# Prompt stick-breaking attention rewritten as a telescoped sum over value differences, with the mask added on the PE and Q/K operands laid out by DMA

A Trainium2 kernel in Tile, reviewed for correctness before it was run.

## The reference

~~~python
import jax, jax.numpy as jnp
from jax import lax
import numpy as np
D_MODEL = 1024
BATCH = 1
SEQ = 512
DEPTH = 1
DEC_BATCH = 1
DEC_SEQ = 32
PAST_LEN = 128
CHUNK = 64
N_HEADS = 16
HEAD_DIM = D_MODEL // N_HEADS
ATT_DIM = N_HEADS * HEAD_DIM
CONV_DIM = D_MODEL
CONV_GROUPS = 16
CONV_WIDTH = 3
D_FF = ((8 * D_MODEL // 3 + 255) // 256) * 256
Q_BLOCK = 128
N_MOD = 6
EPS = 1e-6
SPLITS = [ATT_DIM, 2 * ATT_DIM, 3 * ATT_DIM,
          3 * ATT_DIM + CONV_DIM, 3 * ATT_DIM + 2 * CONV_DIM, 3 * ATT_DIM + 3 * CONV_DIM,
          3 * ATT_DIM + 3 * CONV_DIM + D_MODEL]
IN_DIM = 3 * ATT_DIM + 3 * CONV_DIM + 2 * D_MODEL
kernel_name = "hybrid_stickbreak_shortconv_convffn_step"
def rms_norm(x, gain):
    x32 = x.astype(jnp.float32)
    y = x32 * lax.rsqrt(jnp.mean(x32 * x32, axis=-1, keepdims=True) + EPS)
    return (y * gain.astype(jnp.float32)).astype(x.dtype)
def modulate(xn, shift, scale):
    return xn * (1 + scale[:, None, :]) + shift[:, None, :]
def causal_dwconv(u, prev, w, b):
    t = u.shape[1]
    u_pad = jnp.concatenate([prev.astype(u.dtype), u], axis=1)
    y = sum((w[i] * u_pad[:, i:i + t] for i in range(CONV_WIDTH)), b)
    return y, u_pad[:, u_pad.shape[1] - (CONV_WIDTH - 1):]
def stick_breaking(q, k, v, q_pos, k_pos):
    z = jnp.einsum("bqhd,bkhd->bhqk", q.astype(jnp.float32), k.astype(jnp.float32)) * (HEAD_DIM ** -0.5)
    mask = k_pos[None, :] < q_pos[:, None]
    log_keep = jnp.where(mask, jax.nn.log_sigmoid(-z), 0.0)
    suffix = lax.cumsum(log_keep, axis=3, reverse=True) - log_keep
    a = jnp.where(mask, jnp.exp(jax.nn.log_sigmoid(z) + suffix), 0.0)
    o = jnp.einsum("bhqk,bkhd->bqhd", a, v.astype(jnp.float32))
    return o.astype(v.dtype)
def stick_breaking_blocked(q, k, v):
    b, t, h, d = q.shape
    nb = t // Q_BLOCK
    qb = q.reshape(b, nb, Q_BLOCK, h, d).transpose(1, 0, 2, 3, 4)
    pb = jnp.arange(t).reshape(nb, Q_BLOCK)
    k_pos = jnp.arange(t)
    ob = lax.map(lambda a: stick_breaking(a[0], k, v, a[1], k_pos), (qb, pb))
    return ob.transpose(1, 0, 2, 3, 4).reshape(b, t, h, d)
def trunk_layer(x, c, past_k, past_v, conv_prev, ffn_prev,
                w_ada, b_ada, g_norm1, w_in, w_conv, b_conv, w_branch_a, w_branch_b, w_out,
                g_norm2, w_up, w_fconv, b_fconv, w_down):
    bsz, t, _ = x.shape
    mod = jax.nn.silu(c) @ w_ada + b_ada
    shift1, scale1, gate1, shift2, scale2, gate2 = jnp.split(mod, N_MOD, axis=-1)
    h = modulate(rms_norm(x, g_norm1), shift1, scale1)
    q, k, v, b_gate, c_gate, u_in, g_a, g_b = jnp.split(h @ w_in, SPLITS, axis=-1)
    q = q.reshape(bsz, t, N_HEADS, HEAD_DIM)
    k = k.reshape(bsz, t, N_HEADS, HEAD_DIM)
    v = v.reshape(bsz, t, N_HEADS, HEAD_DIM)
    if past_k is None:
        o_a = stick_breaking_blocked(q, k, v)
    else:
        p = past_k.shape[1]
        k_all = jnp.concatenate([past_k.astype(k.dtype), k], axis=1)
        v_all = jnp.concatenate([past_v.astype(v.dtype), v], axis=1)
        o_a = stick_breaking(q, k_all, v_all, p + jnp.arange(t), jnp.arange(p + t))
    conv_out, new_conv = causal_dwconv(c_gate * u_in, conv_prev, w_conv, b_conv)
    o_b = b_gate * conv_out
    merged = (jax.nn.sigmoid(g_a) * (o_a.reshape(bsz, t, ATT_DIM) @ w_branch_a)
              + jax.nn.sigmoid(g_b) * (o_b @ w_branch_b))
    x = x + gate1[:, None, :] * (merged @ w_out)
    h2 = modulate(rms_norm(x, g_norm2), shift2, scale2)
    up, gate = jnp.split(h2 @ w_up, 2, axis=-1)
    up_c, new_ffn = causal_dwconv(up, ffn_prev, w_fconv, b_fconv)
    x = x + gate2[:, None, :] * ((jax.nn.silu(up_c) * gate) @ w_down)
    return x, k, v, new_conv, new_ffn
def setup_inputs(seed: int = 0) -> dict:
    key = jax.random.key(seed)
    ks = iter(jax.random.split(key, 32))
    f32 = jnp.float32
    def nrm(shape, scale=1.0):
        return jax.random.normal(next(ks), shape, f32) * scale
    def gain(shape):
        return 1.0 + nrm(shape, 0.02)
    return {
        "x_prompt": nrm((BATCH, SEQ, D_MODEL)),
        "x_sample": nrm((DEC_BATCH, DEC_SEQ, D_MODEL)),
        "cache_k": nrm((DEPTH, DEC_BATCH, PAST_LEN, N_HEADS, HEAD_DIM)),
        "cache_v": nrm((DEPTH, DEC_BATCH, PAST_LEN, N_HEADS, HEAD_DIM)),
        "state_conv": nrm((DEPTH, DEC_BATCH, CONV_WIDTH - 1, CONV_DIM)),
        "state_ffn_conv": nrm((DEPTH, DEC_BATCH, CONV_WIDTH - 1, D_FF)),
        "c_prompt": nrm((BATCH, D_MODEL)),
        "c_sample": nrm((DEC_BATCH, D_MODEL)),
        "w_ada": nrm((DEPTH, D_MODEL, N_MOD * D_MODEL), 0.5 * D_MODEL ** -0.5),
        "b_ada": nrm((DEPTH, N_MOD * D_MODEL), 0.01),
        "g_norm1": gain((DEPTH, D_MODEL)),
        "w_in": nrm((DEPTH, D_MODEL, IN_DIM), D_MODEL ** -0.5),
        "w_conv": nrm((DEPTH, CONV_WIDTH, CONV_DIM), CONV_WIDTH ** -0.5),
        "b_conv": nrm((DEPTH, CONV_DIM), 0.01),
        "w_branch_a": nrm((DEPTH, ATT_DIM, D_MODEL), ATT_DIM ** -0.5),
        "w_branch_b": nrm((DEPTH, CONV_DIM, D_MODEL), CONV_DIM ** -0.5),
        "w_out": nrm((DEPTH, D_MODEL, D_MODEL), D_MODEL ** -0.5),
        "g_norm2": gain((DEPTH, D_MODEL)),
        "w_up": nrm((DEPTH, D_MODEL, 2 * D_FF), D_MODEL ** -0.5),
        "w_fconv": nrm((DEPTH, CONV_WIDTH, D_FF), CONV_WIDTH ** -0.5),
        "b_fconv": nrm((DEPTH, D_FF), 0.01),
        "w_down": nrm((DEPTH, D_FF, D_MODEL), D_FF ** -0.5),
        "g_final": gain((D_MODEL,)),
    }
def reference(x_prompt, x_sample, cache_k, cache_v, state_conv, state_ffn_conv, c_prompt, c_sample,
              w_ada, b_ada, g_norm1, w_in, w_conv, b_conv, w_branch_a, w_branch_b, w_out,
              g_norm2, w_up, w_fconv, b_fconv, w_down, g_final):
    bp = x_prompt.shape[0]
    xp, xs = x_prompt, x_sample
    kp, vp, cp, fp, ks_, vs_, cs_, fs_ = [], [], [], [], [], [], [], []
    for l in range(DEPTH):
        lw = (w_ada[l], b_ada[l], g_norm1[l], w_in[l], w_conv[l], b_conv[l], w_branch_a[l],
              w_branch_b[l], w_out[l], g_norm2[l], w_up[l], w_fconv[l], b_fconv[l], w_down[l])
        zero_conv = jnp.zeros((bp, CONV_WIDTH - 1, CONV_DIM), xp.dtype)
        zero_ffn = jnp.zeros((bp, CONV_WIDTH - 1, D_FF), xp.dtype)
        xp, k1, v1, c1, f1 = trunk_layer(xp, c_prompt, None, None, zero_conv, zero_ffn, *lw)
        xs, k2, v2, c2, f2 = trunk_layer(xs, c_sample, cache_k[l], cache_v[l], state_conv[l],
                                         state_ffn_conv[l], *lw)
        kp.append(k1); vp.append(v1); cp.append(c1); fp.append(f1)
        ks_.append(k2); vs_.append(v2); cs_.append(c2); fs_.append(f2)
    y_prompt = rms_norm(xp, g_final)
    y_sample = rms_norm(xs, g_final)
    return (y_prompt, y_sample,
            jnp.stack(kp), jnp.stack(vp), jnp.stack(cp), jnp.stack(fp),
            jnp.stack(ks_), jnp.stack(vs_), jnp.stack(cs_), jnp.stack(fs_))
_drawn_inputs = setup_inputs
def setup_inputs(seed=0):
    import zlib
    import numpy as np
    out = dict(_drawn_inputs(seed))
    spreads = {}
    factors = {'cache_k': 4.923,
     'b_ada': 3.113,
     'b_conv': 24.455,
     'g_norm2': 2.865,
     'b_fconv': 8.0,
     'g_final': 7.831}
    for name, (base, spread) in spreads.items():
        noise = np.random.default_rng([zlib.crc32(name.encode()), seed]).standard_normal(out[name].shape)
        drawn = base * np.exp(spread * noise) if base else spread * noise
        out[name] = __import__('jax').numpy.asarray(drawn.astype(out[name].dtype))
    for name, factor in factors.items():
        out[name] = (out[name] * factor).astype(out[name].dtype)
    return out
~~~

## The kernel before

This version passed the check below.

~~~python
from collections import deque
from contextlib import ExitStack
import numpy as np
import concourse.bacc as bacc
import concourse.bass as bass
import concourse.tile as tile
from concourse import mybir
from concourse.bass_utils import run_bass_kernel_spmd
from concourse.masks import make_identity
F32 = mybir.dt.float32
F32R = mybir.dt.float32r
AF = mybir.ActivationFunctionType
ALU = mybir.AluOpType
PSUM = bass.MemoryType.PSUM
P = 128
D = 1024
KD = D // P
SEQ = 512
DS = 32
T = SEQ + DS
H = 16
HD = 64
NP = H // 2
PAST = 128
DFF = 2816
KF = DFF // P
CW = 3
EPS = 1e-6
NB = SEQ // P
HP = SEQ // 2
HS = DS // 2
HT = HP + HS
VEC = {}
_n = 0
for _name, _w in (("g1", KD), ("g2", KD), ("gf", KD), ("bada", 6 * KD), ("wc", CW * KD), ("bc", KD),
                  ("wf", CW * KF), ("bf", KF), ("ct", 2 * KD), ("sc", 2 * KD), ("sf", 2 * KF)):
    VEC[_name] = (_n, _w)
    _n += _w
NVEC = _n
def build(tc, a):
    nc = tc.nc
    ctx = ExitStack()
    with ctx:
        cp = ctx.enter_context(tc.tile_pool(name="const", bufs=1))
        wp = ctx.enter_context(tc.tile_pool(name="weights", bufs=1))
        hp = ctx.enter_context(tc.tile_pool(name="hp", bufs=1))
        ident = cp.tile([P, P], F32, name="ident")
        make_identity(nc, ident)
        ones = cp.tile([P, P], F32, name="ones")
        nc.gpsimd.memset(ones, 1.0)
        zero = cp.tile([P, 1], F32, name="zero")
        nc.gpsimd.memset(zero, 0.0)
        eps = cp.tile([P, 1], F32, name="eps")
        nc.gpsimd.memset(eps, EPS)
        vec = cp.tile([P, NVEC], F32, name="vec")
        newc = cp.tile([P, KD, 4], F32, name="newc")
        newf = cp.tile([P, KF, 4], F32, name="newf")
        def V(name, i=0, n=1):
            s, _ = VEC[name]
            return vec[:, s + i:s + i + n]
        def two(t):
            return t.rearrange("p (a c) -> p a c", a=2)
        def parts(t):
            return t[:, :, 0:HP], t[:, :, HP:HT]
        def inorder(t):
            return two(t[:, 0:SEQ]), two(t[:, SEQ:T])
        def split(hi, lo, x, eng=nc.vector):
            nc.scalar.copy(hi, x)
            eng.tensor_tensor(lo, x, hi.bitcast(F32), ALU.subtract)
        def load_w(src, nk=KD, pool=wp, hl_bufs=2, lo=nc.vector):
            raw = wp.tile([P, KD, P], F32, tag="raw", bufs=4, name="raw")
            nc.sync.dma_start(raw[:, :nk], src)
            wh = pool.tile([P, KD, P], F32R, tag="wh", bufs=hl_bufs, name="wh")
            wl = pool.tile([P, KD, P], F32R, tag="wl", bufs=hl_bufs, name="wl")
            nc.scalar.copy(wh[:, :nk], raw[:, :nk])
            lo.tensor_tensor(wl[:, :nk], raw[:, :nk], wh[:, :nk].bitcast(F32), ALU.subtract)
            return wh, wl
        HALF = ((0, HT), (HT, T))
        def mm3_steps(ps, wh, wl, xh, xl, k0=0, nk=KD, first=True, last=True, cols=HALF):
            for k in range(nk):
                for w, xs in ((wh, (xh, xl)), (wl, (xh,))):
                    for n, x in enumerate(xs):
                        s = first and k == 0 and w is wh and n == 0
                        e = last and k == nk - 1 and w is wl
                        for i, (c0, c1) in enumerate(cols):
                            nc.tensor.matmul(ps[:, i, 0:c1 - c0], w[:, k], x[:, k0 + k, c0:c1], start=s, stop=e)
                yield
        def mm3(*args, **kw):
            for _ in mm3_steps(*args, **kw):
                pass
        acc_pools = deque()
        def acc():
            acc_pools.rotate(-1)
            return acc_pools[-1].tile([P, 2, 512], F32, tag="mm", name="ps")[:, :, 0:HT]
        def proj(w, x):
            if not isinstance(w, tuple):
                w = load_w(w)
            ps = acc()
            mm3(ps, *w, *x)
            return ps
        def steps(src, post, lo):
            w = src if isinstance(src, tuple) else load_w(src, lo=lo)
            ps = acc()
            yield from mm3_steps(ps, *w, *x)
            post(ps)
        queue = deque()
        def task(post, j, w, lo=nc.vector):
            queue.append(steps(w, lambda ps: post(j, ps), lo))
        def fill(n):
            while n and queue:
                try:
                    next(queue[0])
                    n -= 1
                except StopIteration:
                    queue.popleft()
        def after(inst, earlier):
            tc.add_manual_dep(inst.ins, earlier.ins.name,
                              mybir.DependencyInfo(mybir.DependencyClass.NoSync, mybir.DependencyReason.DATA))
        def log_tables(earlier):
            t = nc.scalar.add_instruction(mybir.InstLoadActFuncSet(
                name=nc.get_next_instruction_name(), act_func_set_id=6, engine=mybir.EngineType.Activation,
                ins=[], outs=[]))
            after(t, earlier)
            return t
        def rstd_of(pool, ss_ps, y, tables):
            v = pool.tile(list(y.shape), F32, tag="nv", bufs=1, name="nv")
            t = pool.tile(list(y.shape), F32, tag="nt", bufs=1, name="nt")
            after(nc.scalar.activation(t, ss_ps, AF.Ln, scale=1.0 / D, bias=eps), tables)
            nc.vector.tensor_scalar(v, ss_ps, 1.0 / D, EPS, ALU.mult, ALU.add)
            nc.scalar.activation(y, t, AF.Exp, scale=-0.5)
            nc.vector.scalar_tensor_tensor(t, y, -0.5, y, ALU.mult, ALU.mult)
            nc.vector.tensor_tensor(t, t, v, ALU.mult)
            nc.vector.scalar_tensor_tensor(y, t, 1.5, y, ALU.add, ALU.mult)
        hh = hp.tile([P, KD, T], F32R, tag="hh", name="hh")
        hl = hp.tile([P, KD, T], F32R, tag="hl", name="hl")
        x = (hh, hl)
        W = a["w_in"]
        adp = tc.alloc_tile_pool(name="ada", bufs=1)
        mods = cp.tile([P, 6, KD, 2], F32, name="mods")
        cbc = adp.tile([P, 2, D], F32, name="cbc")
        nc.scalar.dma_start(vec, a["vec"])
        b1 = cp.tile([P, 2, KD], F32, name="b1")
        for i, s in enumerate((1, 4)):
            nc.vector.tensor_scalar(b1[:, i], V("bada", s * KD, KD), 1.0, None, ALU.add)
        adum = adp.tile([P, D], F32, name="adum")
        def dot(raw, sums):
            for n in range(2):
                nc.vector.scalar_tensor_tensor(adum, raw, 1.0, cbc[:, n], ALU.mult, ALU.mult,
                                               accum_out=sums[:, n:n + 1])
        def ada(s, t):
            raw = wp.tile([P, D], F32, tag="raw", bufs=4, name="araw")
            nc.sync.dma_start(raw, a["w_ada"][s * KD + t])
            sums = adp.tile([P, 2], F32, tag="sums", bufs=4, name="sums")
            dot(raw, sums)
            if s == 4:
                nc.vector.tensor_scalar(mods[:, s, t], sums, b1[:, 1, t:t + 1], V("g2", t), ALU.add, ALU.mult)
            else:
                nc.vector.tensor_scalar(mods[:, s, t], sums, V("bada", s * KD + t), None, ALU.add)
        fp = tc.alloc_tile_pool(name="flat", bufs=1, side="right")
        qp = tc.alloc_tile_pool(name="qkv", bufs=1, side="right")
        def row(name):
            return fp.tile([P, T + 4], F32, tag="f", bufs=4, name=name)
        def flat(ps, name):
            f = row(name)[:, 0:T]
            for s, d in zip(parts(ps), inorder(f)):
                nc.scalar.copy(d, s)
            return f
        halves = [(e, slice(e * HD, e * HD + HD), slice(HD - e * HD, 2 * HD - e * HD)) for e in range(2)]
        qts, kts, vfs = {}, {}, {}
        def queries(j, ps):
            qt = qp.tile([P, 2, T], F32R, tag="qt", bufs=2, name="qt")
            qf = row("qf")[:, 0:T]
            nc.scalar.copy(two(qf), ps)
            for e, s, o_ in halves:
                nc.scalar.copy(qt[s, e], qf[s])
                nc.vector.tensor_tensor(qt[o_, e], qf[s], qt[s, e].bitcast(F32), ALU.subtract)
            nc.gpsimd.tensor_copy(two(qs[:, j]), two(qf)[:, :, HP:HT])
            qts[j] = qt
        def keys(j, ps):
            kf = flat(ps, "kf")
            nc.sync.dma_start(a["k"][:, j], kf)
            kt = qp.tile([P, 2, 2, T], F32R, tag="kt", bufs=2, name="kt")
            for e, s, o_ in halves:
                nc.vector.tensor_copy(kt[s, e, 0], kf[s])
                nc.scalar.copy(kt[o_, e, 0], kf[s])
                nc.vector.tensor_tensor(kt[s, e, 1], kf[s], kt[s, e, 0].bitcast(F32), ALU.subtract)
                nc.scalar.copy(kt[o_, e, 1], kt[s, e, 1].bitcast(F32))
            nc.gpsimd.tensor_copy(ks[:, j, 0:DS], kf[:, SEQ:T])
            kts[j] = kt
        def values(j, ps):
            vfs[j] = flat(ps, "vf")
            nc.gpsimd.tensor_copy(vs[:, j], vfs[j][:, SEQ:T])
            nc.sync.dma_start(a["v"][:, j], vfs[j])
        def values_t(j):
            vf = vfs.pop(j)
            vt = qp.tile([P, NB, 4, HD], F32R, tag="vt", bufs=2, name="vt")
            tp = po.tile([P, 512], F32, tag="o", name="tp")
            for i in range(NB):
                nc.tensor.transpose(tp[:, i * P:(i + 1) * P], vf[:, i * P:(i + 1) * P], ident)
            tv = tp.rearrange("p (i e d) -> p i e d", i=NB, e=2)
            nc.scalar.copy(vt[:, :, 0::3], tv)
            nc.vector.tensor_tensor(vt[:, :, 1:3], tv, vt[:, :, 0::3].bitcast(F32), ALU.subtract)
            return vt
        smp = tc.alloc_tile_pool(name="smp", bufs=1)
        qs = smp.tile([P, NP, DS], F32, name="qs")
        ks = smp.tile([P, NP, DS + PAST], F32, name="ks")
        vs = smp.tile([P, NP, DS], F32, name="vs")
        stp = tc.alloc_tile_pool(name="start", bufs=1)
        pmm = ctx.enter_context(tc.tile_pool(name="pmm", bufs=2, space=PSUM))
        acc_pools.append(pmm)
        pst = tc.alloc_tile_pool(name="pst", bufs=1, space=PSUM)
        slots = [pst.tile([P, 2, 512], F32, tag=f"s{n}", name=f"slot{n}") for n in range(2)]
        xt = stp.tile([P, KD, T], F32, name="xt")
        sct = stp.tile([P, KD, 2], F32, name="sct")
        nc.scalar.activation(sct, V("ct", 0, 2 * KD).rearrange("p (k n) -> p k n", n=2), AF.Silu)
        for k in range(KD):
            nc.sync.dma_start(xt[:, k], a["x"][:, k])
        nc.sync.dma_start(cbc, a["c"].rearrange("(o n) d -> o n d", o=1).broadcast_to([P, 2, D]))
        silu = nc.scalar.activation(cbc, cbc, AF.Silu)
        sacc1 = stp.tile([P, T], F32, name="sacc1")
        for k in range(KD):
            sq = sacc1 if k == 0 else stp.tile([P, T], F32, tag="sq", bufs=3, name="sq")
            nc.scalar.activation(sq, xt[:, k], AF.Square)
            if k:
                nc.vector.tensor_tensor(sacc1, sacc1, sq, ALU.add)
        ss = slots[0][:, :, 0:HT]
        for i in range(2):
            nc.tensor.matmul(ss[:, i], ones, two(sacc1)[:, i], start=True, stop=True)
        y1 = stp.tile([P, T], F32, name="y1")
        rstd_of(stp, ss, two(y1), log_tables(silu))
        b1g = stp.tile([P, KD], F32, name="b1g")
        nc.vector.tensor_tensor(b1g, b1[:, 0], V("g1", 0, KD), ALU.mult)
        mt = pmm.tile([P, 2, 512], F32, tag="mm", name="mt")
        def mod(s, k, on_pe):
            raw = stp.tile([P, D], F32, tag="araw", bufs=7, name="mraw")
            nc.sync.dma_start(raw, a["w_shift"][k] if on_pe else a["w_ada"][s * KD + k])
            if on_pe:
                rows = mt[0:2, 0, k % 4 * P:k % 4 * P + P]
                for i in range(KD):
                    nc.tensor.matmul(rows, sct[:, i], raw[:, i * P:i * P + P], start=i == 0, stop=i == KD - 1,
                                     skip_group_check=True)
                rc = stp.tile([2, P], F32, tag="rc", bufs=2, name="rc")
                nc.scalar.copy(rc, rows)
                sums = mt[:, 1, 2 * k:2 * k + 2]
                nc.tensor.transpose(sums, rc, ident[0:2, 0:2])
            else:
                sums = stp.tile([P, 2], F32, tag="sums", bufs=4, name="sums0")
                dot(raw, sums)
            if s:
                nc.scalar.activation(mods[:, 1, k], sums, AF.Identity, scale=V("g1", k), bias=b1g[:, k:k + 1])
            else:
                nc.scalar.activation(mods[:, 0, k], sums, AF.Identity, bias=V("bada", k))
        ws = []
        for k in range(KD):
            if k in (1, 2, 4, 5):
                src = (W[0], W[KD], W[2 * KD], W[1])[len(ws)]
                ws.append(load_w(src, pool=stp if len(ws) < 2 else wp, lo=nc.gpsimd))
            mod(1, k, False)
            mod(0, k, k not in (5, 6))
            hf = xt[:, k]
            (nc.gpsimd if k in (1, 2, 4, 6) else nc.vector).tensor_tensor(hf, hf, y1, ALU.mult)
            for n, v in enumerate(parts(two(hf))):
                nc.scalar.activation(v, v, AF.Identity, scale=mods[:, 1, k, n:n + 1], bias=mods[:, 0, k, n:n + 1])
            split(hh[:, k], hl[:, k], hf, nc.gpsimd if k in (4, 5) else nc.vector)
        for w, slot, post in zip(ws, slots, (queries, keys)):
            ps = slot[:, :, 0:HT]
            mm3(ps, *w, *x)
            post(0, ps)
        task(values, 0, ws[2])
        task(queries, 1, ws[3])
        fill(13)
        pst.release()
        stp.release()
        pz = tc.alloc_tile_pool(name="pz", bufs=3, space=PSUM)
        po = tc.alloc_tile_pool(name="po", bufs=1, space=PSUM)
        op = tc.alloc_tile_pool(name="op", bufs=1)
        oh = op.tile([P, NP, T], F32R, name="oh")
        ol = op.tile([P, NP, T], F32R, name="ol")
        sp = tc.alloc_tile_pool(name="stick", bufs=1)
        SEG = [sum(SEQ - P * i + 1 for i in range(b)) for b in range(NB)]
        NSEG = SEG[-1] + P + 1
        keeps = []
        for n in range(2):
            t = sp.tile([P, NSEG], F32, name=f"keep{n}")
            for b in range(NB):
                nc.gpsimd.memset(t[:, SEG[b]:SEG[b] + 1], 1.0)
            keeps.append(t)
        def mm(out, l, r, s=False, t=False):
            nc.tensor.matmul(out, l, r, start=s, stop=t, skip_group_check=True)
        def causal(t, width, fill):
            pat = [[1, width]] if len(t.shape) == 2 else [[0, t.shape[1]], [1, width]]
            nc.gpsimd.affine_select(out=t, in_=t, pattern=pat, compare_op=ALU.is_gt, fill=fill, base=0,
                                    channel_multiplier=-1)
        def scores(j, e):
            qt, kt, kp = qts[j], kts[j], keeps[e]
            sg = sp.tile([P, NSEG], F32, tag="sg", bufs=2, name="sg")
            for g in ((0,), (1,), (2, 3)):
                z = pz.tile([P, 512], F32, tag="z", name="z")
                c = 0
                for b in g:
                    w = SEQ - P * b
                    q0 = (0, P, HT, HT + P)[b]
                    for l_ in range(2):
                        mm(z[:, c:c + w], qt[:, e, q0:q0 + P], kt[:, e, l_, P * b:SEQ], s=c == 0 and l_ == 0)
                    c += w
                c = 0
                for b in g:
                    w = SEQ - P * b
                    s0 = SEG[b]
                    kb, sb = kp[:, s0 + 1:s0 + 1 + w], sg[:, s0:s0 + w]
                    nc.scalar.activation(kb, z[:, c:c + w], AF.Sigmoid, scale=-(HD ** -0.5))
                    nc.scalar.activation(sb, z[:, c:c + w], AF.Sigmoid, scale=HD ** -0.5)
                    causal(kb[:, 0:P], P, 1.0)
                    causal(sb[:, 0:P], P, 0.0)
                    nc.vector.tensor_tensor_scan(kb, kb, zero.broadcast_to([P, w]), 1.0, ALU.mult, ALU.add)
                    nc.vector.tensor_tensor(sb, sb, kp[:, s0:s0 + w], ALU.mult)
                    c += w
            return sg
        ROWS = ((0, 1), (2,), (3,))
        def transposed(sg):
            out = []
            for g in ROWS:
                at = pz.tile([P, 512], F32, tag="z", name="at")
                c = 0
                for i in g:
                    for b in range(i + 1):
                        s0 = SEG[b] + P * (i - b)
                        nc.tensor.transpose(at[:, c + P * b:c + P * b + P], sg[:, s0:s0 + P], ident)
                    c += P * (i + 1)
                ah = sp.tile([P, 512], F32R, tag="ah", bufs=3, name="ah")
                al = sp.tile([P, 512], F32R, tag="al", bufs=3, name="al")
                split(ah[:, :c], al[:, :c], at[:, :c])
                out.append((ah, al))
            return out
        def weighted(j, e, rows, vt):
            o = po.tile([P, 512], F32, tag="o", name="o")
            for g, hl_ in zip(ROWS, rows):
                c = 0
                for i in g:
                    w = P * (i + 1)
                    for n, s_ in enumerate(hl_):
                        mm(o[:, 0:w], vt[:, i, 2 * e:2 * e + 2].rearrange("p a d -> p (a d)"), s_[:, c:c + w],
                           s=i == 0 and n == 0, t=i == NB - 1 and n == 1)
                    c += w
            s, d = slice(HD - e * HD, 2 * HD - e * HD), slice(e * HD, e * HD + HD)
            ot = sp.tile([P, 512], F32, tag="ot", bufs=1, name="ot")
            nc.scalar.copy(ot[d], o[s])
            nc.vector.tensor_tensor(ot[d], o[d], ot[d], ALU.add)
            dh, dl = (two(t[:, j])[d, :, 0:HP] for t in (oh, ol))
            nc.scalar.copy(dh, two(ot[d]))
            nc.vector.tensor_tensor(dl, two(ot[d]), dh.bitcast(F32), ALU.subtract)
        def padded(t):
            return two(t[:, 0:SEQ]), two(t[:, SEQ + 2:SEQ + 2 + DS])
        def pads(u, state):
            nc.gpsimd.memset(u[:, SEQ:SEQ + 2], 0.0)
            nc.gpsimd.tensor_copy(u[:, T + 2:T + 4], state)
        def last_rows(out, u):
            nc.gpsimd.tensor_copy(out[:, 0:2], u[:, 0:2])
            nc.gpsimd.tensor_copy(out[:, 2:4], u[:, SEQ + 2:SEQ + 4])
        def conv(c, u, w, b, i):
            c = c[:, 0:T + 2]
            nc.vector.tensor_scalar(c, u[:, 0:T + 2], V(w, 3 * i + 2), V(b, i), ALU.mult, ALU.add)
            for n in (1, 2):
                nc.vector.scalar_tensor_tensor(c, u[:, n:n + T + 2], V(w, 3 * i + 2 - n), c, ALU.mult, ALU.add)
            return c
        convs, bfs = {}, {}
        def conv_b(j, ps):
            bfs[j] = two(row("bf")[:, 0:T])
            nc.scalar.copy(bfs[j], ps)
        def conv_c(j, ps):
            convs[j] = two(row("cf")[:, 0:T])
            nc.scalar.copy(convs[j], ps)
        def conv_u(j, ps):
            cu = row("cu")
            pads(cu, V("sc", 2 * j, 2))
            for s, c_, d in zip(parts(ps), parts(convs[j]), padded(cu)):
                nc.vector.tensor_tensor(d, s, c_, ALU.mult)
            last_rows(newc[:, j], cu)
            cv = conv(row("cv"), cu, "wc", "bc", j)
            for s, c_ in zip(parts(bfs[j]), padded(cv)):
                nc.vector.tensor_tensor(s, s, c_, ALU.mult)
            ready.append(j)
            split_b()
        bhl, ready = [], []
        def split_b():
            if bhl:
                while ready:
                    j = ready.pop()
                    split(two(bhl[0][:, j]), two(bhl[1][:, j]), bfs.pop(j))
        for j in range(NP):
            if j + 1 < NP:
                task(keys, j + 1, W[KD + j + 1], nc.gpsimd)
                task(values, j + 1, W[2 * KD + j + 1])
            if j + 2 < NP:
                task(queries, j + 2, W[j + 2], nc.gpsimd)
        for j in range(KD):
            for post, i in ((conv_b, 3), (conv_c, 4), (conv_u, 5)):
                task(post, j, W[i * KD + j])
        earlier = None
        for j in range(NP):
            for e in range(2):
                sg = scores(j, e)
                fill(3)
                if earlier:
                    weighted(*earlier)
                if e == 0:
                    vt = values_t(j)
                fill(8)
                earlier = (j, e, transposed(sg), vt)
                fill(4 if j or e else 6)
        weighted(*earlier)
        sp.release()
        qp.release()
        def sample_steps(p0):
            npair, ng = NP // 2, 2
            kw = PAST + DS
            vc = sap.tile([P, npair, 4, HD], F32R, tag="vc", name="vc")
            raw = wp.tile([P, npair, P], F32, tag="raw", bufs=4, name="vraw")
            nc.sync.dma_start(raw, a["cache_v"][:, p0:p0 + npair])
            rv = raw.rearrange("p j (e d) -> p j e d", e=2)
            nc.scalar.copy(vc[:, :, 0::3], rv)
            nc.vector.tensor_tensor(vc[:, :, 1:3], rv, vc[:, :, 0::3].bitcast(F32), ALU.subtract)
            vo = sap.tile([DS, npair, 4, HD], F32R, tag="vo", name="vo")
            tp = pz.tile([P, 512], F32, tag="z", name="tps")
            for i in range(npair):
                nc.tensor.transpose(tp[0:DS, i * P:i * P + P], vs[:, p0 + i], ident)
            rv = tp[0:DS].rearrange("p (j e d) -> p j e d", j=npair, e=2)
            nc.scalar.copy(vo[:, :, 0::3], rv)
            nc.vector.tensor_tensor(vo[:, :, 1:3], rv, vo[:, :, 0::3].bitcast(F32), ALU.subtract)
            zt = pz.tile([P, 512], F32, tag="z", name="zt")
            z = zt[:, 0:ng * kw].rearrange("p (g c) -> p g c", g=ng)
            heads = [(g, r, p0 + 2 * g + r // 2, r % 2) for g in range(ng) for r in range(4)]
            for g, r, j, e in heads:
                rows, dims = slice(r * DS, r * DS + DS), slice(e * HD, e * HD + HD)
                nc.tensor.matmul(z[rows, g], qs[dims, j], ks[dims, j], start=g == 0, stop=g == ng - 1,
                                 skip_group_check=True, tile_position=(e * HD, r * DS))
            yield
            kp = sap.tile([P, ng, kw + 1], F32, tag="skp", name="skp")
            sg = sap.tile([P, ng, kw], F32, tag="ssg", name="ssg")
            nc.gpsimd.memset(kp[:, :, 0:1], 1.0)
            nc.scalar.activation(kp[:, :, 1:], z, AF.Sigmoid, scale=-(HD ** -0.5))
            nc.scalar.activation(sg, z, AF.Sigmoid, scale=HD ** -0.5)
            for r in range(4):
                rows = slice(r * DS, r * DS + DS)
                causal(kp[rows, :, 1:DS + 1], DS, 1.0)
                causal(sg[rows, :, 0:DS], DS, 0.0)
            for g in range(ng):
                nc.vector.tensor_tensor_scan(kp[:, g, 1:], kp[:, g, 1:], zero.broadcast_to([P, kw]), 1.0, ALU.mult, ALU.add)
            nc.vector.tensor_tensor(sg, sg, kp[:, :, 0:kw], ALU.mult)
            yield
            at = pz.tile([P, 512], F32, tag="z", name="sat")
            n = ng * P
            for g in range(ng):
                nc.tensor.transpose(at[:, g * P:g * P + P], sg[:, g, DS:kw], ident)
                nc.tensor.transpose(at[0:DS, n + g * P:n + g * P + P], sg[:, g, 0:DS], ident)
            sa = sap.tile([P, 2, 2 * n], F32R, tag="sa", name="sa")
            split(sa[:, 0, 0:n], sa[:, 1, 0:n], at[:, 0:n])
            split(sa[0:DS, 0, n:2 * n], sa[0:DS, 1, n:2 * n], at[0:DS, n:2 * n])
            yield
            o = po.tile([P, 512], F32, tag="o", name="so")
            for h, (g, r, j, e) in enumerate(heads):
                cs = slice(h * DS, h * DS + DS)
                own = slice(n + h * DS, n + h * DS + DS)
                lc = vc[:, j - p0, 2 * e:2 * e + 2].rearrange("p a d -> p (a d)")
                lo = vo[:, j - p0, 2 * e:2 * e + 2].rearrange("p a d -> p (a d)")
                out = o[:, 2 * h * DS:2 * h * DS + 2 * DS].rearrange("p (a t) -> p a t", a=2)
                mm(out, lc, sa[:, :, cs], s=h == 0)
                mm(out, lo, sa[0:DS, :, own], t=h == len(heads) - 1)
            o2 = o.rearrange("p (h a t) -> p h a t", a=2, t=DS)
            os_ = sap.tile([P, 2 * npair, DS], F32, tag="os", name="os")
            nc.scalar.copy(os_, o2[:, :, 0])
            nc.vector.tensor_tensor(os_, o2[:, :, 1], os_, ALU.add)
            o4 = os_.rearrange("p (j e) t -> p j e t", e=2)
            for e, d, s in halves:
                ot = sap.tile([P, npair, 2, DS], F32, tag="sot", bufs=2, name="sot")
                nc.scalar.copy(ot[d, :, 0], o4[s, :, e])
                nc.vector.tensor_tensor(ot[d, :, 1], o4[d, :, e], ot[d, :, 0], ALU.add)
                for i in range(2):
                    dh, dl = (t[d, p0:p0 + npair, i * HT + HP:i * HT + HT] for t in (oh, ol))
                    r = ot[d, :, 1, i * HS:i * HS + HS]
                    nc.scalar.copy(dh, r)
                    nc.vector.tensor_tensor(dl, r, dh.bitcast(F32), ALU.subtract)
        bp = tc.alloc_tile_pool(name="bp", bufs=1, side="right")
        bh = bp.tile([P, NP, T], F32R, name="bh")
        bl = bp.tile([P, NP, T], F32R, name="bl")
        bhl += [bh, bl]
        split_b()
        sap = tc.alloc_tile_pool(name="sample", bufs=1)
        nc.sync.dma_start(ks[:, :, DS:], a["cache_k"])
        fill(12)
        for p0 in (0, NP // 2):
            for _ in sample_steps(p0):
                fill(8)
            fill(16)
        fill(len(queue) * (KD + 1))
        nc.sync.dma_start(a["newc"], newc)
        sap.release()
        for p in (po, pz):
            p.release()
        acc_pools += [ctx.enter_context(tc.tile_pool(name="pm3", bufs=1, space=PSUM)), pmm]
        pss = ctx.enter_context(tc.tile_pool(name="pss", bufs=2, space=PSUM))
        mbp = tc.alloc_tile_pool(name="mb", bufs=1)
        mb = mbp.tile([P, KD, T], F32, name="mb")
        todo = [(s, t) for s in (2, 4, 3, 5) for t in range(KD)]
        mp = None
        for b, w0, wb, br in ((0, 7 * KD, "w_branch_b", (bh, bl)), (1, 6 * KD, "w_branch_a", (oh, ol))):
            if b:
                bp.release()
                fp.release()
                early = tc.alloc_tile_pool(name="early", bufs=1, side="right")
                mp = tc.alloc_tile_pool(name="merge", bufs=1, side="right")
                mh = mp.tile([P, KD, T], F32R, name="mh")
                ml = mp.tile([P, KD, T], F32R, name="ml")
            for m in range(KD):
                ps = proj(W[w0 + m], x)
                sg = mbp.tile([P, 2, HT], F32, tag="sg", bufs=2, name="sgm")
                last = nc.scalar.activation(sg, ps, AF.Sigmoid)
                ps = proj(load_w(a[wb][m], lo=nc.gpsimd), br)
                if b == 0:
                    nc.vector.tensor_tensor(two(mb[:, m]), ps, sg, ALU.mult)
                else:
                    nc.vector.tensor_tensor(sg, ps, sg, ALU.mult)
                    nc.vector.tensor_tensor(mb[:, m], mb[:, m], sg.rearrange("p a c -> p (a c)"), ALU.add)
                    split(mh[:, m], ml[:, m], mb[:, m])
                for s, t in (todo.pop(0), todo.pop(0)):
                    ada(s, t)
        mbp.release()
        op.release()
        smp.release()
        adp.release()
        xp = ctx.enter_context(tc.tile_pool(name="xp", bufs=1))
        xr = xp.tile([P, KD, T], F32, name="xr")
        for k in range(KD):
            nc.sync.dma_start(xr[:, k], a["x"][:, k])
        sacc = xp.tile([P, T], F32, name="sacc")
        rs = xp.tile([P, T], F32, name="rs")
        sq2 = xp.tile([P, T], F32, name="sq2")
        def streams(c0, c1):
            e = c0 // HT * HT + HP
            return [(n, a_, b_) for n, a_, b_ in ((0, c0, min(c1, e)), (1, max(c0, e), c1)) if a_ < b_]
        def residual(ps, s, m, c0, c1):
            for n, a_, b_ in streams(c0, c1):
                r = xr[:, m, a_:b_]
                added = nc.vector.scalar_tensor_tensor(r, ps[:, a_ - c0:b_ - c0], mods[:, s, m, n:n + 1], r,
                                                       ALU.mult, ALU.add)
            sq = sacc[:, c0:c1] if m == 0 else sq2[:, c0:c1] if m == KD - 1 else \
                xp.tile([P, HT], F32, tag="sq", bufs=2, name="sq")
            nc.scalar.activation(sq, xr[:, m, c0:c1], AF.Square)
            if 0 < m < KD - 1:
                nc.gpsimd.tensor_tensor(sacc[:, c0:c1], sacc[:, c0:c1], sq, ALU.add)
            return added
        def norm(c0, c1, tables, parts_):
            ss = pss.tile([P, 512], F32, tag="ss", name="ssh")[:, 0:c1 - c0]
            for n, t in enumerate(parts_):
                nc.tensor.matmul(ss, ones, t[:, c0:c1], start=n == 0, stop=n == 1)
            rstd_of(xp, ss, rs[:, c0:c1], tables)
        h2h = hp.tile([P, KD, T], F32R, tag="hh", name="h2h")
        h2l = hp.tile([P, KD, T], F32R, tag="hl", name="h2l")
        def h2(c0, c1, earlier=None):
            for k in range(KD):
                hf = xp.tile([P, HT], F32, tag="hf", bufs=6, name="hf2")
                nc.gpsimd.tensor_tensor(hf, xr[:, k, c0:c1], rs[:, c0:c1], ALU.mult)
                for n, a_, b_ in streams(c0, c1):
                    v = hf[:, a_ - c0:b_ - c0]
                    v = nc.vector.tensor_scalar(v, v, mods[:, 4, k, n:n + 1], mods[:, 3, k, n:n + 1], ALU.mult, ALU.add)
                    if earlier and k >= 5:
                        after(v, earlier)
                split(h2h[:, k, c0:c1], h2l[:, k, c0:c1], hf)
        tables = log_tables(last)
        wo = tc.alloc_tile_pool(name="wo", bufs=1)
        NW = 4
        for m in range(KD - NW):
            ps = proj(a["w_out"][m], (mh, ml))
            for i, c in enumerate(HALF):
                residual(ps[:, i], 2, m, *c)
        late = [(m, load_w(a["w_out"][m], pool=wo, hl_bufs=NW)) for m in range(KD - NW, KD)]
        def out_half(i):
            for m, w in late:
                ps = acc()[:, 0:1]
                mm3(ps, *w, mh, ml, cols=(HALF[i],))
                done = residual(ps[:, 0], 2, m, *HALF[i])
            return done
        def up_half(i):
            for w, ps in first.values():
                mm3(ps[:, i:i + 1], *w, h2h, h2l, cols=(HALF[i],))
        out_half(0)
        done = out_half(1)
        with tc.high_priority():
            norm(*HALF[0], tables, (sq2, sacc))
        h2(*HALF[0], done)
        first = {m: (load_w(a["w_up"][m], pool=early, hl_bufs=3), acc()) for m in (0, KF, 1)}
        with tc.high_priority():
            norm(*HALF[1], tables, (sq2, sacc))
        up_half(0)
        h2(*HALF[1])
        up_half(1)
        wo.release()
        ftp = ctx.enter_context(tc.tile_pool(name="ftmp", bufs=1))
        mp.release()
        early.release()
        ffp = ctx.enter_context(tc.tile_pool(name="ffn", bufs=1))
        fh = ffp.tile([P, KF, T], F32R, name="fh")
        fl = ffp.tile([P, KF, T], F32R, name="fl")
        for f in range(KF):
            ps = first[f][1] if f in first else proj(a["w_up"][f], (h2h, h2l))
            up = ftp.tile([P, T + 4], F32, tag="up", bufs=1, name="up")
            pads(up, V("sf", 2 * f, 2))
            for src, d in zip(parts(ps), padded(up)):
                nc.scalar.copy(d, src)
            last_rows(newf[:, f], up)
            cv = conv(ftp.tile([P, T + 2], F32, tag="cv", bufs=1, name="fcv"), up, "wf", "bf", f)
            last = nc.scalar.activation(cv, cv, AF.Silu)
            ps = first[KF][1] if f == 0 else proj(a["w_up"][KF + f], (h2h, h2l))
            gf = ftp.tile([P, T], F32, tag="gf", bufs=1, name="gf")
            for s_, d, c_ in zip(parts(ps), parts(two(gf)), padded(cv)):
                nc.vector.tensor_tensor(d, s_, c_, ALU.mult)
            split(fh[:, f], fl[:, f], gf)
        nc.sync.dma_start(a["newf"], newf)
        steps = [(k0, min(KD, KF - k0)) for k0 in range(0, KF, KD)]
        for m in range(KD - 1):
            ps = acc()
            for k0, nk in steps:
                wh, wl = load_w(a["w_down"][m][:, k0:k0 + nk], nk)
                mm3(ps, wh, wl, fh, fl, k0, nk, k0 == 0, k0 + nk == KF)
            for i, c in enumerate(HALF):
                residual(ps[:, i], 5, m, *c)
            nc.scalar.activation(xr[:, m], xr[:, m], AF.Copy, scale=V("gf", m))
        tables = log_tables(last)
        m = KD - 1
        lh = hp.tile([P, KF, P], F32R, tag="hh", name="lh")
        ll = hp.tile([P, KF, P], F32R, tag="hl", name="ll")
        for k0, nk in steps:
            raw = wp.tile([P, KD, P], F32, tag="raw", bufs=4, name="raw")
            nc.sync.dma_start(raw[:, :nk], a["w_down"][m][:, k0:k0 + nk])
            nc.scalar.copy(lh[:, k0:k0 + nk], raw[:, :nk])
            nc.vector.tensor_tensor(ll[:, k0:k0 + nk], raw[:, :nk], lh[:, k0:k0 + nk].bitcast(F32), ALU.subtract)
        for c in HALF:
            ps = acc()[:, 0:1]
            mm3(ps, lh, ll, fh, fl, 0, KF, cols=(c,))
            residual(ps[:, 0], 5, m, *c)
            norm(*c, tables, (sacc, sq2))
            cs = slice(*c)
            for g in ((0,), (1, 2), (3, 4, 5), (6, 7)):
                for k in g:
                    r = xr[:, k, cs]
                    if k == KD - 1:
                        nc.vector.scalar_tensor_tensor(r, r, V("gf", k), rs[:, cs], ALU.mult, ALU.mult)
                    else:
                        (nc.gpsimd if k in (1, 4, 6) else nc.vector).tensor_tensor(r, r, rs[:, cs], ALU.mult)
                ks_ = slice(g[0], g[-1] + 1)
                nc.sync.dma_start(a["y"][:, ks_, cs], xr[:, ks_, cs])
def kernel(**inputs):
    i = {n: np.asarray(v) for n, v in inputs.items()}
    def cols(t):
        p, s = t[:SEQ][::-1], t[SEQ:][::-1]
        return np.concatenate([p[:HP], s[:HS], p[HP:], s[HS:]])
    def feat(t):
        return t.T.reshape(-1, P, t.shape[0]).transpose(1, 0, 2)
    def tiles(w):
        k, m = w.shape
        return w.reshape(k // P, P, m // P, P).transpose(2, 1, 0, 3)
    def per(t):
        t = t.reshape(-1, t.shape[-1])
        return feat(t).reshape(P, -1)
    vec = [per(i[n]) for n in ("g_norm1", "g_norm2", "g_final", "b_ada", "w_conv", "b_conv", "w_fconv", "b_fconv")]
    vec += [per(np.concatenate([i["c_prompt"], i["c_sample"]]))]
    vec += [per(i[n][0, 0, ::-1]) for n in ("state_conv", "state_ffn_conv")]
    arrays = {
        "x": feat(cols(np.concatenate([i["x_prompt"][0], i["x_sample"][0]]))),
        "c": np.concatenate([i["c_prompt"], i["c_sample"]]),
        "vec": np.concatenate(vec, axis=1),
        "w_shift": tiles(i["w_ada"][0, :, :D]).reshape(KD, P, D),
        "w_ada": i["w_ada"][0].T.reshape(6 * KD, P, D),
        "w_in": tiles(i["w_in"][0]),
        "w_branch_a": tiles(i["w_branch_a"][0]),
        "w_branch_b": tiles(i["w_branch_b"][0]),
        "w_out": tiles(i["w_out"][0]),
        "w_up": tiles(i["w_up"][0]),
        "w_down": tiles(i["w_down"][0]),
        "cache_k": feat(i["cache_k"][0, 0, ::-1].reshape(PAST, D)),
        "cache_v": i["cache_v"][0, 0, ::-1].reshape(PAST, NP, P),
    }
    outs = {"y": (P, KD, T), "k": (P, KD, T), "v": (P, KD, T), "newc": (P, KD, 4), "newf": (P, KF, 4)}
    nc = bacc.Bacc("TRN2", target_bir_lowering=False, num_devices=1)
    feed, aps = {}, {}
    for n, t in arrays.items():
        t = np.ascontiguousarray(t)
        feed[f"in_{n}_dram"] = t
        aps[n] = nc.dram_tensor(f"in_{n}_dram", t.shape, mybir.dt.from_np(t.dtype), kind="ExternalInput").ap()
    for n, s in outs.items():
        aps[n] = nc.dram_tensor(f"out_{n}_dram", s, F32, kind="ExternalOutput").ap()
    with tile.TileContext(nc) as tc:
        build(tc, aps)
    r = run_bass_kernel_spmd(nc, [feed], core_ids=[0])
    g = {n: np.asarray(r.results[0][f"out_{n}_dram"]).transpose(2, 1, 0) for n in outs}
    g = {n: t.reshape(t.shape[0], -1) for n, t in g.items()}
    y = g["y"]
    y_prompt = np.concatenate([y[:HP], y[HT:HT + HP]])[None, ::-1]
    y_sample = np.concatenate([y[HP:HT], y[HT + HP:]])[None, ::-1]
    (kp, ks), (vp, vs) = ((t[:SEQ][::-1], t[SEQ:][::-1]) for t in (g["k"].reshape(T, H, HD), g["v"].reshape(T, H, HD)))
    (cp, cs), (fp, fs) = ((t[1::-1], t[:1:-1]) for t in (g["newc"], g["newf"]))
    return (y_prompt, y_sample, kp[None, None], vp[None, None], cp[None, None], fp[None, None],
            ks[None, None], vs[None, None], cs[None, None], fs[None, None])
~~~

## The change

The change drops the explicit attention weights for the prompt. With K the inclusive running product of sigmoid(-z), the output equals the block's first value row plus the sum of K times the difference of neighbouring value rows, so one sigmoid and one scan replace two sigmoids, two selects, a scan and a multiply. The causal mask becomes an extra matmul that adds -2^99 to the diagonal block. Queries and keys are split once into high and low parts (`qo`, `ko`) and SBUF-to-SBUF DMAs place them in both partition halves, which takes work off the Scalar and Vector engines.

~~~diff
--- before.py
+++ after.py
@@ -158,46 +158,51 @@
                 nc.vector.tensor_scalar(mods[:, s, t], sums, V("bada", s * KD + t), None, ALU.add)
         fp = tc.alloc_tile_pool(name="flat", bufs=1, side="right")
         qp = tc.alloc_tile_pool(name="qkv", bufs=1, side="right")
         def row(name):
-            return fp.tile([P, T + 4], F32, tag="f", bufs=4, name=name)
+            return fp.tile([P, T + 4], F32, tag="f", bufs=6, name=name)
         def flat(ps, name):
             f = row(name)[:, 0:T]
             for s, d in zip(parts(ps), inorder(f)):
                 nc.scalar.copy(d, s)
             return f
         halves = [(e, slice(e * HD, e * HD + HD), slice(HD - e * HD, 2 * HD - e * HD)) for e in range(2)]
         qts, kts, vfs = {}, {}, {}
         def queries(j, ps):
-            qt = qp.tile([P, 2, T], F32R, tag="qt", bufs=2, name="qt")
             qf = row("qf")[:, 0:T]
             nc.scalar.copy(two(qf), ps)
+            qo = qp.tile([P, 2, T], F32R, tag="qo", bufs=1, name="qo")
+            split(qo[:, 0], qo[:, 1], qf)
+            nc.gpsimd.tensor_copy(two(qs[:, j]), two(qf)[:, :, HP:HT])
+            qt = qp.tile([P, 2, T], F32R, tag="qt", bufs=2, name="qt")
             for e, s, o_ in halves:
-                nc.scalar.copy(qt[s, e], qf[s])
-                nc.vector.tensor_tensor(qt[o_, e], qf[s], qt[s, e].bitcast(F32), ALU.subtract)
-            nc.gpsimd.tensor_copy(two(qs[:, j]), two(qf)[:, :, HP:HT])
+                nc.sync.dma_start(qt[s, e].bitcast(F32), qo[s, 0].bitcast(F32))
+                nc.sync.dma_start(qt[o_, e].bitcast(F32), qo[s, 1].bitcast(F32))
             qts[j] = qt
         def keys(j, ps):
             kf = flat(ps, "kf")
             nc.sync.dma_start(a["k"][:, j], kf)
-            kt = qp.tile([P, 2, 2, T], F32R, tag="kt", bufs=2, name="kt")
+            ko = qp.tile([P, 2, SEQ], F32R, tag="ko", bufs=1, name="ko")
+            split(ko[:, 0], ko[:, 1], kf[:, 0:SEQ])
+            nc.gpsimd.tensor_copy(ks[:, j, 0:DS], kf[:, SEQ:T])
+            kt = qp.tile([P, 2, 2, SEQ], F32R, tag="kt", bufs=2, name="kt")
             for e, s, o_ in halves:
-                nc.vector.tensor_copy(kt[s, e, 0], kf[s])
-                nc.scalar.copy(kt[o_, e, 0], kf[s])
-                nc.vector.tensor_tensor(kt[s, e, 1], kf[s], kt[s, e, 0].bitcast(F32), ALU.subtract)
-                nc.scalar.copy(kt[o_, e, 1], kt[s, e, 1].bitcast(F32))
-            nc.gpsimd.tensor_copy(ks[:, j, 0:DS], kf[:, SEQ:T])
+                nc.sync.dma_start(kt[s, e].bitcast(F32), ko[s].bitcast(F32))
+                nc.sync.dma_start(kt[o_, e].bitcast(F32), ko[s].bitcast(F32))
             kts[j] = kt
         def values(j, ps):
             vfs[j] = flat(ps, "vf")
             nc.gpsimd.tensor_copy(vs[:, j], vfs[j][:, SEQ:T])
             nc.sync.dma_start(a["v"][:, j], vfs[j])
         def values_t(j):
-            vf = vfs.pop(j)
+            vf = vfs[j]
+            df = row("df")[:, 0:SEQ]
+            nc.vector.tensor_tensor(df[:, 0:SEQ - 1], vf[:, 1:SEQ], vf[:, 0:SEQ - 1], ALU.subtract)
+            nc.scalar.mul(df[:, SEQ - 1:SEQ], vf[:, SEQ - 1:SEQ], -1.0)
             vt = qp.tile([P, NB, 4, HD], F32R, tag="vt", bufs=2, name="vt")
-            tp = po.tile([P, 512], F32, tag="o", name="tp")
+            tp = pz.tile([P, 512], F32, tag="z", name="tp")
             for i in range(NB):
-                nc.tensor.transpose(tp[:, i * P:(i + 1) * P], vf[:, i * P:(i + 1) * P], ident)
+                nc.tensor.transpose(tp[:, i * P:(i + 1) * P], df[:, i * P:(i + 1) * P], ident)
             tv = tp.rearrange("p (i e d) -> p i e d", i=NB, e=2)
             nc.scalar.copy(vt[:, :, 0::3], tv)
             nc.vector.tensor_tensor(vt[:, :, 1:3], tv, vt[:, :, 0::3].bitcast(F32), ALU.subtract)
             return vt
@@ -276,47 +281,45 @@
         op = tc.alloc_tile_pool(name="op", bufs=1)
         oh = op.tile([P, NP, T], F32R, name="oh")
         ol = op.tile([P, NP, T], F32R, name="ol")
         sp = tc.alloc_tile_pool(name="stick", bufs=1)
-        SEG = [sum(SEQ - P * i + 1 for i in range(b)) for b in range(NB)]
-        NSEG = SEG[-1] + P + 1
-        keeps = []
-        for n in range(2):
-            t = sp.tile([P, NSEG], F32, name=f"keep{n}")
-            for b in range(NB):
-                nc.gpsimd.memset(t[:, SEG[b]:SEG[b] + 1], 1.0)
-            keeps.append(t)
+        SEG = [sum(SEQ - P * i for i in range(b)) for b in range(NB)]
+        NSEG = SEG[-1] + P
+        never = sp.tile([P, P], F32R, name="never")
+        unit = sp.tile([P, P], F32R, name="unit")
+        nm = sp.tile([P, P], F32, name="nm")
+        nc.gpsimd.memset(nm, 0.0)
+        nc.gpsimd.affine_select(out=nm, in_=nm, pattern=[[1, P]], compare_op=ALU.is_gt, fill=-(2.0 ** 99), base=0,
+                                channel_multiplier=-1)
+        nc.scalar.copy(never, nm)
+        nc.scalar.copy(unit, ident)
         def mm(out, l, r, s=False, t=False):
             nc.tensor.matmul(out, l, r, start=s, stop=t, skip_group_check=True)
         def causal(t, width, fill):
             pat = [[1, width]] if len(t.shape) == 2 else [[0, t.shape[1]], [1, width]]
             nc.gpsimd.affine_select(out=t, in_=t, pattern=pat, compare_op=ALU.is_gt, fill=fill, base=0,
                                     channel_multiplier=-1)
         def scores(j, e):
-            qt, kt, kp = qts[j], kts[j], keeps[e]
-            sg = sp.tile([P, NSEG], F32, tag="sg", bufs=2, name="sg")
+            qt, kt = qts[j], kts[j]
+            kp = sp.tile([P, NSEG], F32, tag="keep", bufs=2, name="keep")
             for g in ((0,), (1,), (2, 3)):
                 z = pz.tile([P, 512], F32, tag="z", name="z")
                 c = 0
                 for b in g:
                     w = SEQ - P * b
                     q0 = (0, P, HT, HT + P)[b]
                     for l_ in range(2):
                         mm(z[:, c:c + w], qt[:, e, q0:q0 + P], kt[:, e, l_, P * b:SEQ], s=c == 0 and l_ == 0)
+                    mm(z[:, c:c + P], unit, never)
                     c += w
                 c = 0
                 for b in g:
                     w = SEQ - P * b
-                    s0 = SEG[b]
-                    kb, sb = kp[:, s0 + 1:s0 + 1 + w], sg[:, s0:s0 + w]
+                    kb = kp[:, SEG[b]:SEG[b] + w]
                     nc.scalar.activation(kb, z[:, c:c + w], AF.Sigmoid, scale=-(HD ** -0.5))
-                    nc.scalar.activation(sb, z[:, c:c + w], AF.Sigmoid, scale=HD ** -0.5)
-                    causal(kb[:, 0:P], P, 1.0)
-                    causal(sb[:, 0:P], P, 0.0)
                     nc.vector.tensor_tensor_scan(kb, kb, zero.broadcast_to([P, w]), 1.0, ALU.mult, ALU.add)
-                    nc.vector.tensor_tensor(sb, sb, kp[:, s0:s0 + w], ALU.mult)
                     c += w
-            return sg
+            return kp
         ROWS = ((0, 1), (2,), (3,))
         def transposed(sg):
             out = []
             for g in ROWS:
@@ -331,8 +334,9 @@
                 al = sp.tile([P, 512], F32R, tag="al", bufs=3, name="al")
                 split(ah[:, :c], al[:, :c], at[:, :c])
                 out.append((ah, al))
             return out
+        ots = {}
         def weighted(j, e, rows, vt):
             o = po.tile([P, 512], F32, tag="o", name="o")
             for g, hl_ in zip(ROWS, rows):
                 c = 0
@@ -342,14 +346,19 @@
                         mm(o[:, 0:w], vt[:, i, 2 * e:2 * e + 2].rearrange("p a d -> p (a d)"), s_[:, c:c + w],
                            s=i == 0 and n == 0, t=i == NB - 1 and n == 1)
                     c += w
             s, d = slice(HD - e * HD, 2 * HD - e * HD), slice(e * HD, e * HD + HD)
-            ot = sp.tile([P, 512], F32, tag="ot", bufs=1, name="ot")
+            if e == 0:
+                ots[j] = sp.tile([P, 512], F32, tag="ot", bufs=1, name="ot")
+            ot = ots[j]
             nc.scalar.copy(ot[d], o[s])
             nc.vector.tensor_tensor(ot[d], o[d], ot[d], ALU.add)
-            dh, dl = (two(t[:, j])[d, :, 0:HP] for t in (oh, ol))
-            nc.scalar.copy(dh, two(ot[d]))
-            nc.vector.tensor_tensor(dl, two(ot[d]), dh.bitcast(F32), ALU.subtract)
+            if e == 1:
+                v0 = vfs.pop(j)[:, 0:SEQ].rearrange("p (b c) -> p b c", b=NB)[:, :, 0:1].broadcast_to([P, NB, P])
+                o4 = ot.rearrange("p (b c) -> p b c", b=NB)
+                nc.vector.tensor_tensor(o4, o4, v0, ALU.add)
+                dh, dl = (two(t[:, j])[:, :, 0:HP] for t in (oh, ol))
+                split(dh, dl, two(ots.pop(j)))
         def padded(t):
             return two(t[:, 0:SEQ]), two(t[:, SEQ + 2:SEQ + 2 + DS])
         def pads(u, state):
             nc.gpsimd.memset(u[:, SEQ:SEQ + 2], 0.0)
@@ -388,12 +397,12 @@
                     j = ready.pop()
                     split(two(bhl[0][:, j]), two(bhl[1][:, j]), bfs.pop(j))
         for j in range(NP):
             if j + 1 < NP:
-                task(keys, j + 1, W[KD + j + 1], nc.gpsimd)
+                task(keys, j + 1, W[KD + j + 1])
                 task(values, j + 1, W[2 * KD + j + 1])
             if j + 2 < NP:
-                task(queries, j + 2, W[j + 2], nc.gpsimd)
+                task(queries, j + 2, W[j + 2])
         for j in range(KD):
             for post, i in ((conv_b, 3), (conv_c, 4), (conv_u, 5)):
                 task(post, j, W[i * KD + j])
         earlier = None
@@ -410,8 +419,12 @@
                 fill(4 if j or e else 6)
         weighted(*earlier)
         sp.release()
         qp.release()
+        def causal(t, width, fill):
+            pat = [[1, width]] if len(t.shape) == 2 else [[0, t.shape[1]], [1, width]]
+            nc.gpsimd.affine_select(out=t, in_=t, pattern=pat, compare_op=ALU.is_gt, fill=fill, base=0,
+                                    channel_multiplier=-1)
         def sample_steps(p0):
             npair, ng = NP // 2, 2
             kw = PAST + DS
             vc = sap.tile([P, npair, 4, HD], F32R, tag="vc", name="vc")
~~~

## The check

The check is the build for the chip, then a run in the instruction-level simulator with its race detector on. The run must end, and the outputs must be finite and agree with the reference within bounds. The ways it can end:

A. it passes
B. a data race: two accesses to the same memory (SBUF, PSUM or DRAM) that nothing orders, a PSUM bank conflict among them
C. a semaphore race: a wait that different increments can meet, or an increment or clear that is not ordered with a wait and can change what the wait sees
D. deadlock or hang: instructions wait on each other for ever, whether the build finds the cycle, the simulator stops, or the run times out
E. NaN or inf turns up in an output or on the way
F. wrong values: finite, but they differ from the reference by more than the check allows
G. a read of memory that was never written or still holds another tile's data, or an access out of bounds
H. the build refuses the kernel: no space, an operand or instruction that the hardware rules do not allow, or a check of the builder such as low-precision accumulation
I. the chip stops the program with an error

## The review, before the run

**Algebra.** Time is reversed, so a_j = K_{j-1} - K_j. Hence o = v_first + sum K_j (v_{j+1} - v_j), with the last difference equal to -v. `df` matches this, including `nc.scalar.mul(df[:, SEQ - 1:SEQ], ..., -1.0)`. `v0` picks column 128b for query block b, the first key that block scans. `SEG` loses its +1 in step with `kp`, and `transposed` uses the new `SEG`. Safe.

**Mask.** `never` is 0 where c > p and -2^99 elsewhere, and `unit.T @ never` returns it. After the scale of -1/8 the sigmoid sees about 2^96 and gives 1. Everything stays finite. A masked run telescopes to the first visible value, with rounding near 1e-6.

**PSUM z.** Only the first matmul of the bank has `s`. Block 3 at column 256 finds its bits cleared and overwrites, and the mask matmul follows the two score matmuls and accumulates. `tp` moves to tag "z" (three slots) and is evacuated at once. Safe.

**Q/K layout.** The halves of `qt` and `kt` receive the same high and low parts as before. `kt` shrinks to `SEQ`, and no read goes past it. The F32 bitcasts on both DMA sides avoid a cast, which the Sync queue cannot do. A builder rule that F32R matmul operands come from a rounding instruction could object to these DMA writes. The bytes were rounded in `qo`/`ko`, but no line closes that doubt.

**Row slots, tag "f", six buffers.** `vf` now lives until `weighted(j, 1)`, and each `bf` lives until `bhl` exists.
- Fill counts put `df` 6 at step 198, `conv_u` 1 at 225, `df` 7 at 228 and `conv_u` 2 near 249.
- At `df` 6 the live rows are vf5, vf6, vf7, bf0, cf0 and df6, which is six.
- At `cu` 1 they are bf0, bf1, cf1, cu1, vf7 and perhaps vf6, again six. `cv` 1 reuses the slot of cf1.
- With slots taken from a free pool this does not lock.

`qo` and `ko` with one buffer wait on `qt`/`kt` slots, which free after scores that do not depend on them. `ot` is shared by e=0 and e=1 and then released. Tile orders the DMAs from tile accesses.

**SBUF space, the place that deserves the least trust.** `fp` and `qp` sit on the right while `stp`, which the change does not touch, is alive on the left. Bytes per partition:
- const 3104, weights 32768, `hp` 34816, `ada` 12416, `smp` 7168: 90272.
- `stp`: `xt` 17408, `araw` 7 x 4096 = 28672, its own `wh`/`wl` 16384, `sq` 6528, `sacc1` and `y1` 4352, `nv`/`nt` 4352, small tiles 1248: 78944. The left side is 169216.
- Right side before: `fp` 4 x 2208 = 8832; `qp` 8704 + 17408 + 8192 = 34304. That is 43136, and the total is 212352.
- Right side after: `fp` 6 x 2208 = 13248; `qp` is `qt` 8704, `qo` 4352, `ko` 4096, `kt` 16384, `vt` 8192 = 41728. That is 54976, and the total is 224192.

The Trainium skill's "SBUF — State Buffer" page gives about 208 KiB usable per partition once the 16 KiB descriptor scratch is taken out, which is 212992. The old version fits with about 500 bytes left. The new one is about 11 KiB over.

The saving in `sp` (34944 down to 26112) does not help, because `sp` is allocated after `stp.release()`. The stick phase itself would fit, at about 206176. `queries` and `keys` for pair 0 write `qp` tiles while `stp` is live, so the two pools must coexist. Pools are sized by all their tags, so `vt` counts even though it is first used later. Only if the 16 KiB scratch were not reserved (limit 229376) would the layout fit.

Chances: A 0.15, B 0.01, C 0.01, D 0.05, E 0.01, F 0.03, G 0.02, H 0.71, I 0.01.

Forecast: H

## The result

The version was refused by the build.

~~~text
ValueError: Not enough space for pool "start" with 77.09375 kb per partition, max_allocated=0 in MemoryType.SB. There was 66 kb per partition left
  Pool allocated at kernel.py:213
  line 706, in kernel: build(tc, aps)
  line 43, in build: with ctx:
~~~

## The repair

A later version passed the same check. Against the failing version:

~~~diff
--- before.py
+++ after.py
@@ -159,7 +159,7 @@
         fp = tc.alloc_tile_pool(name="flat", bufs=1, side="right")
         qp = tc.alloc_tile_pool(name="qkv", bufs=1, side="right")
         def row(name):
-            return fp.tile([P, T + 4], F32, tag="f", bufs=6, name=name)
+            return fp.tile([P, T + 4], F32, tag="f", bufs=5, name=name)
         def flat(ps, name):
             f = row(name)[:, 0:T]
             for s, d in zip(parts(ps), inorder(f)):
@@ -170,7 +170,7 @@
         def queries(j, ps):
             qf = row("qf")[:, 0:T]
             nc.scalar.copy(two(qf), ps)
-            qo = qp.tile([P, 2, T], F32R, tag="qo", bufs=1, name="qo")
+            qo = qp.tile([P, 2, T], F32R, tag="own", bufs=1, name="qo")
             split(qo[:, 0], qo[:, 1], qf)
             nc.gpsimd.tensor_copy(two(qs[:, j]), two(qf)[:, :, HP:HT])
             qt = qp.tile([P, 2, T], F32R, tag="qt", bufs=2, name="qt")
@@ -181,7 +181,7 @@
         def keys(j, ps):
             kf = flat(ps, "kf")
             nc.sync.dma_start(a["k"][:, j], kf)
-            ko = qp.tile([P, 2, SEQ], F32R, tag="ko", bufs=1, name="ko")
+            ko = qp.tile([P, 2, T], F32R, tag="own", bufs=1, name="ko")[:, :, 0:SEQ]
             split(ko[:, 0], ko[:, 1], kf[:, 0:SEQ])
             nc.gpsimd.tensor_copy(ks[:, j, 0:DS], kf[:, SEQ:T])
             kt = qp.tile([P, 2, 2, SEQ], F32R, tag="kt", bufs=2, name="kt")
@@ -195,10 +195,10 @@
             nc.sync.dma_start(a["v"][:, j], vfs[j])
         def values_t(j):
             vf = vfs[j]
-            df = row("df")[:, 0:SEQ]
+            df = sp.tile([P, SEQ], F32, tag="df", bufs=1, name="df")
             nc.vector.tensor_tensor(df[:, 0:SEQ - 1], vf[:, 1:SEQ], vf[:, 0:SEQ - 1], ALU.subtract)
             nc.scalar.mul(df[:, SEQ - 1:SEQ], vf[:, SEQ - 1:SEQ], -1.0)
-            vt = qp.tile([P, NB, 4, HD], F32R, tag="vt", bufs=2, name="vt")
+            vt = sp.tile([P, NB, 4, HD], F32R, tag="vt", bufs=2, name="vt")
             tp = pz.tile([P, 512], F32, tag="z", name="tp")
             for i in range(NB):
                 nc.tensor.transpose(tp[:, i * P:(i + 1) * P], df[:, i * P:(i + 1) * P], ident)
~~~

## Which parts matter

Each of these was run through the same check:

- the repair without its part at lines 162 to 162 (from `return fp.tile([P, T + 4], F32, tag="f", bufs=6, name=name)`) of the failing version: passed the check
- only the part of the repair at lines 162 to 162 (from `return fp.tile([P, T + 4], F32, tag="f", bufs=6, name=name)`) of the failing version: was refused by the build, as before
- only the part of the repair at lines 173 to 173 (from `qo = qp.tile([P, 2, T], F32R, tag="qo", bufs=1, name="qo")`) of the failing version: was refused by the build, as before
- only the part of the repair at lines 184 to 184 (from `ko = qp.tile([P, 2, SEQ], F32R, tag="ko", bufs=1, name="ko")`) of the failing version: was refused by the build, as before
- only the part of the repair at lines 198 to 201 (from `df = row("df")[:, 0:SEQ]`) of the failing version: was refused by the build, as before
- the repair without its part at lines 173 to 173 (from `qo = qp.tile([P, 2, T], F32R, tag="qo", bufs=1, name="qo")`) of the failing version: was refused by the build, as before

## Why

**Fault.** The change enlarges two pools on the right side of SBUF while the untouched pool `stp` ("start") on the left still needs its space. Bytes per partition, tiles padded to 32:

- `fp`: `tag="f", bufs=6` is 6 x 2208 = 13248. With four buffers it was 8832.
- `qp`: `qt` 8704, `qo` 4352, `ko` 4096, `kt` 16384 and `vt` 8192 make 41728. It was 34304; shrinking `kt` to `SEQ` gave back only 1024.
- The right side goes from 43136 to 54976, a growth of 11840.

The left side below `stp` holds const, weights, `hp`, `ada` and `smp`, 90272 in all. `stp` sums to 78944, which is exactly the 77.09375 kb in the message. The message leaves 66 kb for it, about 11 kb too little. Without the 11840 bytes of growth about 77.6 kb would have been left, which is why the old version fitted, narrowly.

The message names "start" because `stp` is allocated after `fp` and `qp` and is the pool that no longer fits. It did not grow itself. `queries` and `keys` for pair 0 write `qp` tiles before `stp.release()`, so these pools must coexist. `vt` is first written later, in `values_t` during the stick phase, but its 8192 bytes belong to `qp` from that pool's allocation onward.

**Repair.** Against the 212992 bytes that the review used as the limit, the failing layout needs 224192.

- Moving `vt` into `sp` saves 8192. `sp` is allocated after `stp.release()`, so these bytes no longer compete with `stp`.
- Giving `qo` and `ko` one tag, "own", with one buffer saves 4096 (4352 + 4096 becomes 4352).
- `bufs=5` saves 2208.

| Version | Total | Run |
|---|---|---|
| full repair | 209696 | passed |
| repair without line 162 | 211904 | passed |
| only line 162 | 221984 | refused |
| only line 173 | 224192 | refused |
| only line 184 | 224448 | refused |
| only lines 198 to 201 | 216000 | refused |
| repair without line 173 | 214048 | refused |

Every run agrees with the sums. Line 173 is needed: without it `qo` keeps its own 4352 bytes. Line 173 or 184 alone saves nothing, because a tag is shared only when both tiles use it. Line 162 is not needed. The repair without line 184 comes to 213792, still over 212992 (not run).

Within lines 198 to 201, only the `vt` move shrinks the space beside `stp`. Moving `df` does not change the size of `fp`, which is set by its `bufs`. It takes one row out of tag "f", which fits with going down to five buffers. The `vt` move without the `df` move was not run.

This is a cure: the coexisting pools really become smaller, and the stick phase still fits, at about 201920 bytes. The mask matmul, the telescoped sum and the DMA placement of Q and K stay as they were in versions that pass, so the refusal does not come from their arithmetic or instructions. Their part in it is space: the DMA placement brought in the staging tiles `qo` and `ko`, 8448 bytes of the growth.

**Not settled.** The failing layout never built, so it is not shown whether `df` in tag "f" with six buffers would have run without a slot deadlock. The exact limit is also not printed; "66 kb" may be rounded.

## On a chip

The build stops before there is a program, so nothing reaches a chip. The limit is not arbitrary: the Trainium skill's "SBUF — State Buffer" page gives 224 KiB active per partition and about 208 KiB usable after the DMA-descriptor scratch, and the pools together want about 219 KiB by the count above. Forcing that layout in would have to take space from the scratch; what that would do is not shown.

## The review in hindsight

The review was right, in letter and in cause. The deciding step was adding up every pool alive at the same moment, including one the diff never mentions: "sit on the right while `stp`, which the change does not touch, is alive on the left". Its figure of 78944 bytes for `stp` is the tool's 77.09375 kb to the byte, and its "about 11 KiB over" agrees with the 66 kb reported left.

Two further steps kept the sum honest. It saw that the saving in `sp` "does not help, because `sp` is allocated after `stp.release()`". It also counted `vt` in full although its first use comes later, and the repair then moved exactly that tile.

The doubt over F32R operands written by DMA is closed by the versions that passed, since they keep those `dma_start` lines. Its claim that six "f" rows do not lock remains untested for the failing version.

## What to carry to other kernels

When a change adds a tag or raises `bufs`, add up all pools alive at the same time, on both sides of SBUF, including pools the diff does not touch. Count every tag of a pool for the pool's whole life, even a tile first written much later. Space saved in a pool that opens only after another is released does not help the earlier phase. Two tiles save space by sharing a tag only if both carry it: here the repair without the rename of `qo` was still refused.
